# A change to a kernel

A Trainium2 kernel in raw Bass. Each change is traced through the code before it is run; then its result is given, and at the end why.

## The inputs

From the reference program:

~~~python
D_MODEL = 1024
BATCH = 1
SEQ = 1024
DEPTH = 1
DEC_BATCH = 8
DEC_SEQ = 1
PAST_LEN = 8192
PAGE_SIZE = 128
GDN_HEAD_DIM = 128
GDN_WIDTH = D_MODEL // 2
GDN_HEADS = GDN_WIDTH // GDN_HEAD_DIM
GDN_CHUNK = 64
CONV_WIDTH = 4
S5_CH_PER_GROUP = 16
S5_WIDTH = D_MODEL - GDN_WIDTH
S5_GROUPS = S5_WIDTH // S5_CH_PER_GROUP
S5_STATE = 64
MIX_WIDTH = GDN_WIDTH + S5_WIDTH
QKV_WIDTH = 3 * GDN_WIDTH
IN_COLS = QKV_WIDTH + GDN_WIDTH + 2 * GDN_HEADS + S5_WIDTH
N_EXPERTS = 16
N_EXPERT_GROUPS = 4
EXPERTS_PER_GROUP = N_EXPERTS // N_EXPERT_GROUPS
TOP_K = 2
D_EXPERT = 256
NORM_EPS = 1e-6
kernel_name = 'hymba_gdn_s5_grouped_moe_step'
~~~

The reference program's inputs, by name, type and shape:

~~~text
x_prompt: float32 [1, 1024, 1024]
x_sample: float32 [8, 1, 1024]
c_prompt: float32 [1, 1024]
c_sample: float32 [8, 1024]
state_conv: float32 [1, 8, 3, 1536]
state_gdn: float32 [1, 8, 4, 128, 128]
state_s5_re: float32 [1, 8, 32, 64]
state_s5_im: float32 [1, 8, 32, 64]
norm1_g: float32 [1, 1024]
norm2_g: float32 [1, 1024]
w_ada: float32 [1, 1024, 6144]
b_ada: float32 [1, 6144]
w_in: float32 [1, 1024, 2568]
conv_w: float32 [1, 4, 1536]
a_log: float32 [1, 4]
dt_bias: float32 [1, 4]
gdn_norm_g: float32 [1, 128]
s5_lambda_re: float32 [1, 32, 64]
s5_lambda_im: float32 [1, 32, 64]
s5_log_dt: float32 [1, 32]
s5_b_re: float32 [1, 32, 64, 16]
s5_b_im: float32 [1, 32, 64, 16]
s5_c_re: float32 [1, 32, 16, 64]
s5_c_im: float32 [1, 32, 16, 64]
s5_d: float32 [1, 512]
s5_glu_w: float32 [1, 512, 512]
s5_glu_b: float32 [1, 512]
s5_norm_g: float32 [1, 512]
w_out: float32 [1, 1024, 1024]
w_router: float32 [1024, 16]
b_router: float32 [16]
w_gate: float32 [1, 16, 1024, 256]
w_up: float32 [1, 16, 1024, 256]
w_down: float32 [1, 16, 256, 1024]
final_g: float32 [1024]
~~~

## The kernel

This version passes the check below. Parts that the changes do not touch are left out, as marked.

~~~python
from contextlib import ExitStack
import concourse.bass as bass
from concourse import mybir
ALU = mybir.AluOpType
ACT = mybir.ActivationFunctionType
AX = mybir.AxisListType
F32 = mybir.dt.float32
I32 = mybir.dt.int32
U32 = mybir.dt.uint32
P = 128
D = 1024
KD = D // P
SEQ = 1024
NT = SEQ // P
DEC = 8
T = SEQ + DEC
HEADS = 4
GW = 512
QKV = 3 * GW
MQ = QKV // P
# ... lines 21 to 24 left out
LAGS = 8
NCH = SEQ // LAGS
# ... lines 27 to 29 left out
SEG = T // 3
# ... lines 31 to 34 left out
    def did(self, ins, name=None):
        ins.then_inc(self.sem, 1)
        self.n += 1
        if name is not None:
            self.at[name] = self.n
    def wait(self, eng, name):
        eng.wait_ge(self.sem, self.at.get(name, 1))
    def drain(self, eng):
        if self.n:
            eng.wait_ge(self.sem, self.n)
def emit(nc, A, O, marks):
    ctx = ExitStack()
    def sem(name):
        return ctx.enter_context(nc.semaphore(name))
# ... lines 49 to 52 left out
    with ctx:
        sb = lambda name, shape, dt=F32: ctx.enter_context(nc.sbuf_tensor(name, shape, dt))
        ps = [ctx.enter_context(nc.psum_tensor(f"bank{i}", [P, 512], F32)) for i in range(8)]
        ident = sb("ident", [P, P])
        vecT = sb("vecT", [P, 117])
        modT = sb("modT", [P, 48, 9])
        hT = sb("hT", [P, KD, T])
        tail = sb("tail", [P, MQ, 3 + DEC])
        small = sb("small", [P, 64])
        cT = sb("cT", [P, KD, 9])
# ... lines 63 to 65 left out
        def room(flat):
            at = [0]
            def part(rows, *shape):
# ... lines 69 to 76 left out
                elif len(shape) == 3:
                    v = v.rearrange("p (a b c) -> p a b c", b=shape[1], c=shape[2])
                return v
            return part
        mid = ctx.enter_context(ExitStack())
        msb = lambda name, shape, dt=F32: mid.enter_context(nc.sbuf_tensor(name, shape, dt))
        V = msb("V", [P, GROUPS, LAGS, CH])
        Vd = msb("Vd", [DEC, GW])
# ... lines 85 to 89 left out
        Q1, Q2 = s5_room(P, 4, P), s5_room(P, 4, P)
        X0 = s5_room(P, GROUPS, DEC)
        J = s5_room(P, P)
        LC = s5_room(P, 2, GROUPS, LAGS + 1)
        LB = s5_room(P, 2, GROUPS, LAGS)
        rho, ph = s5_room(P, GROUPS), s5_room(P, 2, GROUPS)
        s5 = {n: A["s5_" + n][0] for n in ("lambda_re", "lambda_im", "log_dt", "b_re", "b_im", "c_re", "c_im", "d")}
        ROUND = 12582912.0
        mid2 = ctx.enter_context(ExitStack())
        msb = lambda name, shape, dt=F32: mid2.enter_context(nc.sbuf_tensor(name, shape, dt))
        ZO = msb("ZO", [P, 18, GW])
        Z, Og = ZO[:, 0:9, :], ZO[:, 9:18, :]
        X = ZO[:, :, :].rearrange("p i n -> p (i n)").rearrange("p (i d) -> p i d", d=D)
        gates = msb("gates", [P, 9, 8])
        qkvT = msb("qkvT", [P, MQ, T])
        upper = msb("upper", [P, P])
        neg_lo = msb("neg_lo", [P, P])
        big_up = msb("big_up", [P, P])
        bd = msb("bd", [P, 4, P])
# ... lines 109 to 115 stand in the diff
        newrows = crows[0:11, :]
        scratch = room(Og[:, :, :].rearrange("p i n -> p (i n)"))
        lamrow = scratch(GROUPS, 2, P)
        drow = scratch(GROUPS, CH)
        lr, li, dtl = (scratch(P, GROUPS) for _ in range(3))
        B1, wt = scratch(P, GROUPS, CH), scratch(P, GROUPS, CH)
# ... lines 122 to 128 stand in the diff
        w_cols = [0, 512, 1024, QKV, QKV + GW + 8]
        w_land, w_first = [sem("w_in_a"), sem("w_in_b")], sem("w_first")
        cland, vland = sem("c_land"), sem("vec_land")
        x_land = [sem(f"x_land{n}") for n in range(4)]
        ada_land = [[sem(f"ada_land{h}_{n}") for n in range(4)] for h in range(2)]
        XG = ((0, 1), (2, 3), (4, 5), (6, 7, 8))
        early = room(w_ring[:, 1].rearrange("p k n -> p (k n)"))
        crow, sq, vrow = early(9, D), early(P, D), early(117, P)
        ada_row, cP = early(P, 2, 512), early(P, KD, 32)
        A1 = Q1.rearrange("p q n -> p (q n)")[:, 0:72].rearrange("p (k n) -> p k n", k=KD)
        pickq = Q2.rearrange("p q n -> p (q n)")[:, 0:18].rearrange("p (n b) -> p n b", n=2)
        qflat = qkvT[:, :, :].rearrange("p m t -> p (m t)")
        vflat = V[:, :, :, :].rearrange("p g j c -> p (g j c)")
        w_ada = A["w_ada"][0].rearrange("(k p) n -> p k n", p=P)
        def ada_in(h, k):
            flat, at = (qflat, k) if h == 0 else (vflat, k) if k < 4 else (qflat, k + 4)
            return flat[:, at * D:(at + 1) * D].rearrange("p (n c) -> p n c", n=2)
        rows = [(A["b_ada"][0], 48), (A["norm1_g"][0], 8), (A["norm2_g"][0], 8),
                (A["conv_w"][0].rearrange("i n -> (i n)"), 48), (A["gdn_norm_g"][0], 1),
                (A["s5_norm_g"][0], 4)]
        gate_land, conv_land, conv_out = sem("gate_land"), sem("conv_land"), sem("conv_out")
        pe, act, dve, pool = steps("s2_pe"), steps("s2_act"), steps("s2_dve"), steps("s2_pool")
        with nc.Block() as block:
            @block.sync
            def _(sp):
                def load_ada(h):
                    for k in range(KD):
                        src = w_ada[:, k, 0:2 * D].rearrange("p (n h c) -> p h n c", n=2, h=2)[:, h]
                        sp.dma_start(ada_in(h, k), src).then_inc(ada_land[h][k // 2], 16)
                sp.dma_start(crow[0:1, :], A["c_prompt"]).then_inc(cland, 16)
                sp.dma_start(crow[1:9, :], A["c_sample"]).then_inc(cland, 16)
                for n, tiles in enumerate(XG):
                    for i in tiles:
                        if i < NT:
                            sp.dma_start(X[:, i, :], A["x_prompt"][0, i * P:(i + 1) * P, :]).then_inc(x_land[n], 16)
                        else:
                            sp.dma_start(X[0:DEC, NT, :], A["x_sample"].rearrange("b o d -> (b o) d")).then_inc(x_land[n], 16)
                load_ada(0)
                sp.dma_start(w_ring[:, 0, :, 0:256], w_in_v[:, :, 0:256]).then_inc(w_first, 16)
                load_ada(1)
# ... lines 169 to 175 stand in the diff
                dve.wait(sp, "hT1")
                for n, name in enumerate(("lambda_re", "lambda_im")):
                    for rep in range(2):
                        sp.dma_start(lamrow[:, n, rep * ST:(rep + 1) * ST], s5[name]).then_inc(s5_land, 16)
                sp.dma_start(dtl[:, :], s5["log_dt"].unsqueeze(0).to_broadcast([P, GROUPS])).then_inc(s5_land, 16)
                sp.dma_start(drow[:, :], s5["d"].rearrange("(g c) -> g c", c=CH)).then_inc(s5_land, 16)
                b_re, b_im = (s5[n].rearrange("g p c -> p g c") for n in ("b_re", "b_im"))
                for dst, src in ((B1[0:ST], b_re), (B1[ST:P], b_im), (B2[0:ST], b_im), (B2[ST:P], b_re)):
                    sp.dma_start(dst, src).then_inc(s5_land, 16)
                c_re, c_im = (s5[n].rearrange("(q g) c p -> (g c) q p", q=4) for n in ("c_re", "c_im"))
                for dst, src in ((crow1[:, :, 0:ST], c_re), (crow1[:, :, ST:P], c_im), (crow2[:, :, 0:ST], c_im), (crow2[:, :, ST:P], c_re)):
                    sp.dma_start(dst, src).then_inc(s5_c, 16)
                for n, name in enumerate(("state_s5_re", "state_s5_im")):
                    sp.dma_start(x0row[:, :, n * ST:(n + 1) * ST], A[name][0].rearrange("(x b) g p -> (b g) x p", x=2)).then_inc(s5_x0, 16)
                dve.wait(sp, "newrows")
                sp.dma_start(O["conv_p"][0, 0], newrows[0:3, :]).then_inc(conv_out, 16)
                sp.dma_start(O["conv_s"][0, :, 2, :], newrows[3:11, :]).then_inc(conv_out, 16)
                sp.dma_start(O["conv_s"][0, :, 0:2, :], A["state_conv"][0, :, 1:3, :]).then_inc(conv_out, 16)
                sp.wait_ge(conv_out, 48)
            @block.tensor
            def _(t):
# ... lines 197 to 199 left out
                for k in range(KD):
# ... lines 201 to 214 left out
                def ada(h):
# ... lines 216 to 220 left out
                    for k in range(KD):
                        if k % 2 == 0:
                            t.wait_ge(ada_land[h][k // 2], 32)
                        for n in range(2):
                            j = 32 * (2 * n + k % 2)
                            mm = t.matmul(ps[6][j:j + 32, :], cP[:, k, :], ada_in(h, k)[:, n, :], start=(k < 2), stop=(k >= KD - 2))
# ... lines 227 to 242 left out
                def qkv(m, s, ks):
                    q = m // 4
                    for k in ks:
                        mm = t.matmul(ps[3 * (m % 2) + s][:, 0:SEG], w_ring[:, q % 2, k, (m % 4) * P:(m % 4 + 1) * P],
                                      hT[:, k, s * SEG:(s + 1) * SEG], start=(k == 0), stop=(k == KD - 1))
                    return mm
                def modulated(h):
                    dve.wait(t, f"hT{h}")
                    act.wait(t, f"hT{h}")
                lo, hi = range(4), range(4, KD)
# ... lines 253 to 267 left out
                    for s in range(3):
                        mm = qkv(m, s, hi)
                    pe.did(mm, f"qkv{m}")
                    if m == 0:
                        dve.wait(t, "A1_1")
                        conv_state()
                for m in range(2, MQ):
                    q = m // 4
                    if m == 2:
                        t.wait_ge(w_land[0], 16)
                    elif m % 4 == 0:
                        t.wait_ge(w_land[q % 2], 16 * (q // 2 + 1))
                    act.wait(t, f"pre{m - 2}")
                    for s in range(3):
                        mm = qkv(m, s, range(KD))
                    pe.did(mm, f"qkv{m}")
                    if m % 4 == 3:
                        pe.at[f"chunk{q}"] = pe.n
                t.wait_ge(gate_land, 16)
# ... lines 287 to 293 stand in the diff
                t.wait_ge(s5_land, 16 * 10)
                t.transpose(ps[7][:, 0:GROUPS], lamrow[:, 0, :], ident[0:GROUPS, 0:GROUPS])
                t.transpose(ps[7][:, GROUPS:2 * GROUPS], lamrow[:, 1, :], ident[0:GROUPS, 0:GROUPS])
                pe.did(t.transpose(ps[7][0:CH, 64:96], drow[:, :], ident[0:GROUPS, 0:GROUPS]), "lam")
                t.wait_ge(s5_x0, 32)
                for n in range(2):
                    mm = t.transpose(ps[4][:, n * P:(n + 1) * P], x0row[:, n, :], ident[:, :])
                pe.did(mm, "x0")
                dve.wait(t, "gate_rows")
                for step in range(2):
                    q = 3 + step
                    t.wait_ge(w_land[q % 2], 16 * (q // 2 + 1))
                    for i in range(9):
                        n = P if i < NT else DEC
# ... lines 308 to 322 stand in the diff
                            dve.wait(t, "lam")
                            for q4 in range(4):
                                t.transpose(ps[5][:, q4 * P:(q4 + 1) * P], crow1[:, q4, :], ident[:, :])
                                mm = t.transpose(ps[7][:, q4 * P:(q4 + 1) * P], crow2[:, q4, :], ident[:, :])
# ... lines 327 to 333 stand in the diff
                for m in range(MQ):
                    dst = ps[4 + m // 4]
                    mm = t.transpose(dst[0:11, (m % 4) * P:(m % 4 + 1) * P], tail[:, m, :], ident[:, :])
                pe.did(mm, "newrows")
            @block.scalar
            def _(a):
                at = 0
                for v, n in rows:
                    a.dma_start(vrow[at:at + n, :], v.rearrange("(m p) -> m p", p=P)).then_inc(vland, 16)
                    at += n
                a.wait_ge(cland, 32)
                act.did(a.activation(crow[:, :], crow[:, :], ACT.Silu), "silu_c")
                dve.wait(a, "clear_ss")
                def squares(i):
                    n = P if i < NT else DEC
                    a.wait_ge(x_land[min(i // 2, 3)], 32 if i < 6 else 48)
                    act.drain(a)
                    act.did(a.activation(sq[0:n, :], X[0:n, i, :], ACT.Square, accum_out=small[0:n, i:i + 1]), f"ss{i}")
                def root(part, name):
                    dve.wait(a, "ms" + name)
                    act.did(a.activation(small[:, part], small[:, part], ACT.Sqrt), "rms" + name)
                def evict(i):
                    n = P if i < NT else DEC
                    pe.wait(a, f"xT0_{i}")
                    act.did(a.activation(hT[:, 0:4, i * P:i * P + n], ps[i % 3][:, :].rearrange("p (k n) -> p k n", k=4)[:, :, 0:n], ACT.Copy), f"ev0_{i}")
# ... lines 359 to 368 left out
                for h in range(2):
# ... lines 370 to 374 left out
                    for k in (4 * h + 1, 4 * h + 3):
                        act.did(a.activation(hT[:, k, 0:SEQ], hT[:, k, 0:SEQ], ACT.Identity, scale=A1[:, k, 0:1], bias=modT[:, k, 0:1]), f"hT{h}")
                for m in range(MQ):
# ... lines 378 to 382 left out
                    for s in range(3):
                        act.did(a.activation(pre[:, m % 2, 3 + s * SEG:3 + (s + 1) * SEG],
                                             ps[3 * (m % 2) + s][:, 0:SEG], ACT.Copy), f"pre{m}")
                    if m >= 1:
                        dve.wait(a, f"conv{m - 1}")
                        act.did(a.activation(qkvT[:, m - 1, :], qkvT[:, m - 1, :], ACT.Silu))
                dve.wait(a, f"conv{MQ - 1}")
                act.did(a.activation(qkvT[:, MQ - 1, :], qkvT[:, MQ - 1, :], ACT.Silu))
                a.wait_ge(s5_land, 16 * 10)
                act.did(a.activation(dtl[:, :], dtl[:, :], ACT.Exp), "dt")
                for b in range(18):
                    if b == 2:
                        dve.wait(a, "xre")
                        act.did(a.activation(w4[:, 2], w4[:, 0], ACT.Exp), "r1")
                        act.did(a.activation(rho[:, :], w4[:, 0], ACT.Exp, scale=float(LAGS)))
                        dve.wait(a, "red")
                        act.did(a.activation(w4[:, 3], w4[:, 1], ACT.Sin))
                        act.did(a.activation(w4[:, 4], w4[:, 1], ACT.Sin, scale=0.5), "sin")
                    elif b == 3:
                        pe.wait(a, "Q")
                        act.did(a.activation(Q1[:, :, :].rearrange("p q n -> p (q n)"), ps[5][:, :], ACT.Copy))
                        act.did(a.activation(Q2[:, :, :].rearrange("p q n -> p (q n)"), ps[7][:, :], ACT.Copy), "Q")
                        pe.wait(a, "x0")
# ... lines 406 to 411 stand in the diff
                    elif i < NT:
                        act.did(a.activation(V[:, :, i, :], ps[b % 4][:, :].rearrange("p (g c) -> p g c", c=CH), ACT.Copy), f"zu{b}")
                    else:
                        act.did(a.activation(Vd[:, :], ps[b % 4][0:n, :], ACT.Copy), f"zu{b}")
            @block.gpsimd
            def _(g):
                pool.did(g.memset(ident[:, :], 0.0))
                pool.did(g.memset(cP, 0.0), "cT0")
                pool.drain(g)
                pool.did(g.affine_select(out=ident[:, :], in_=ident[:, :], compare_op=ALU.not_equal, fill=1.0,
                                         base=0, pattern=[[-1, P]], channel_multiplier=1), "ident")
# ... lines 423 to 428 stand in the diff
                pool.did(g.memset(Z[:, NT, :], 0.0), "pad")
                pool.did(g.memset(J[:, :], 0.0))
                pool.did(g.memset(LC[:, 0, :, 0:1], 1.0))
                pool.did(g.memset(LC[:, 1, :, 0:1], 0.0))
                pool.drain(g)
                pool.did(g.affine_select(out=J[:, :], in_=J[:, :], compare_op=ALU.not_equal, fill=-1.0, base=-ST,
                                         pattern=[[-1, P]], channel_multiplier=1))
                pool.drain(g)
                pool.did(g.affine_select(out=J[:, :], in_=J[:, :], compare_op=ALU.not_equal, fill=1.0, base=ST,
                                         pattern=[[-1, P]], channel_multiplier=1), "clear")
                pool.did(g.memset(pick[:, :, :], 0.0))
# ... lines 440 to 445 stand in the diff
                pool.did(g.memset(bd[:, :, :], 1.0))
                pool.drain(g)
                pool.did(g.affine_select(out=upper[:, :], in_=upper[:, :], compare_op=ALU.is_ge, fill=0.0,
                                         base=0, pattern=[[1, P]], channel_multiplier=-1))
                pool.did(g.affine_select(out=neg_lo[:, :], in_=neg_lo[:, :], compare_op=ALU.is_ge, fill=-BIG,
                                         base=0, pattern=[[1, P]], channel_multiplier=-1))
                pool.did(g.affine_select(out=big_up[:, :], in_=big_up[:, :], compare_op=ALU.is_ge, fill=0.0,
                                         base=0, pattern=[[1, P]], channel_multiplier=-1))
                for j, b in enumerate((16, 32, 64)):
                    blocks = bd[:, j, :].rearrange("p (n b) -> p n b", b=b)
                    pool.drain(g)
                    pool.did(g.affine_select(out=blocks, in_=blocks, compare_op=ALU.is_ge, fill=0.0,
                                             base=0, pattern=[[-b, P // b], [0, b]], channel_multiplier=1))
                    pool.drain(g)
                    pool.did(g.affine_select(out=blocks, in_=blocks, compare_op=ALU.is_ge, fill=0.0,
                                             base=b - 1, pattern=[[b, P // b], [0, b]], channel_multiplier=-1))
                for j in (3, 2, 1):
                    pool.drain(g)
                    pool.did(g.tensor_tensor(bd[:, j, :], bd[:, j, :], bd[:, j - 1, :], ALU.subtract))
            @block.vector
            def _(v):
# ... lines 467 to 469 left out
                turned = ps[7][:, 0:72].rearrange("p (k n) -> p k n", k=KD)
# ... lines 471 to 482 left out
                def evict(i):
                    n = P if i < NT else DEC
                    pe.wait(v, f"xT1_{i}")
                    dve.did(v.tensor_copy(hT[:, 4:KD, i * P:i * P + n], ps[3 + i % 3][:, :].rearrange("p (k n) -> p k n", k=4)[:, :, 0:n]), f"ev1_{i}")
# ... lines 487 to 498 left out
                def modulation(h):
# ... lines 500 to 513 left out
                    for k in (4 * h, 4 * h + 2):
                        dve.did(v.tensor_scalar(hT[:, k, 0:SEQ], hT[:, k, 0:SEQ], A1[:, k, 0:1], modT[:, k, 0:1], ALU.mult, ALU.add))
                    dve.did(v.tensor_tensor(hT[:, ks, SEQ:T], hT[:, ks, SEQ:T], A1[:, ks, 1:9], ALU.mult))
                    dve.drain(v)
                    dve.did(v.tensor_tensor(hT[:, ks, SEQ:T], hT[:, ks, SEQ:T], modT[:, ks, 1:9], ALU.add), f"hT{h}")
                modulation(0)
                modulation(1)
                pe.wait(v, "conv_state")
                dve.did(v.tensor_copy(convd[:, :, :, :].rearrange("p m i b -> p m b i"),
                                      ps[7][:, 0:24 * MQ].rearrange("p (m b i) -> p m b i", m=MQ, i=3)), "conv_state")
                dve.drain(v)
                for m in range(MQ):
                    act.wait(v, f"pre{m}")
                    w = [vecT[:, CONVW + i * MQ + m:CONVW + i * MQ + m + 1] for i in range(CW)]
                    y, yd = qkvT[:, m, 0:SEQ], qkvT[:, m, SEQ:T]
                    dve.did(v.tensor_copy(tail[:, m, :], pre[:, m % 2, SEQ:3 + T]))
                    dve.did(v.tensor_scalar(yd, convd[:, m, 0, :], w[0], None, ALU.mult))
                    dve.did(v.tensor_scalar(y, pre[:, m % 2, 0:SEQ], w[0], None, ALU.mult))
                    for i in range(1, CW):
                        dve.drain(v)
                        old = convd[:, m, i, :] if i < 3 else pre[:, m % 2, 3 + SEQ:3 + T]
                        dve.did(v.scalar_tensor_tensor(out=yd, in0=old, scalar=w[i], in1=yd, op0=ALU.mult, op1=ALU.add))
                        dve.did(v.scalar_tensor_tensor(out=y, in0=pre[:, m % 2, i:i + SEQ], scalar=w[i], in1=y,
# ... lines 537 to 543 stand in the diff
                        dve.drain(v)
                    dve.did(v.tensor_tensor(out, x, y, op), name)
                def ts(out, x, c1, c2, op1, op2, name=None):
                    dve.drain(v)
                    dve.did(v.tensor_scalar(out, x, c1, c2, op1, op2) if c2 is not None else v.tensor_scalar(out, x, c1, None, op1), name)
                v.wait_ge(s5_land, 16 * 10)
                v.wait_ge(s5_c, 64)
                dve.did(v.tensor_scalar(crow1[:, :, ST:P], crow1[:, :, ST:P], -1.0, None, ALU.mult))
                dve.did(v.tensor_scalar(crow2[:, :, :], crow2[:, :, :], -1.0, None, ALU.mult), "crow")
                dve.did(v.tensor_scalar(B2[0:ST], B2[0:ST], -1.0, None, ALU.mult))
                pe.wait(v, "lam")
                dve.did(v.tensor_copy(lr[:, :], ps[7][:, 0:GROUPS]))
                dve.did(v.tensor_copy(li[:, :], ps[7][:, GROUPS:2 * GROUPS]))
                dve.did(v.tensor_copy(D16[:, :], ps[7][0:CH, 64:96]), "lam")
                act.wait(v, "dt")
                tt(w(0), lr[:, :], dtl[:, :], ALU.mult, "xre")
                tt(w(1), li[:, :], dtl[:, :], ALU.mult)
                ts(w(5), w(1), 1.0 / PI2, ROUND, ALU.mult, ALU.add)
                ts(w(5), w(5), ROUND, None, ALU.subtract, None)
# ... lines 563 to 594 left out
                for k in range(2, LAGS + 1):
# ... lines 596 to 603 left out
                for k in range(LAGS):
                    dve.did(v.tensor_copy(LB[:, :, :, k], LC[:, :, :, LAGS - 1 - k]))
# ... lines 606 to 620 left out
        s2.close()
        s3 = ctx.enter_context(ExitStack())
        t3 = lambda name, shape: s3.enter_context(nc.sbuf_tensor(name, shape, F32))
# ... lines 624 to 630 left out
        sqT = t3("sqT", [P, T])
# ... lines 632 to 640 left out
        Y, vb, kTn, at, qg, kd = (hT[:, :, :].rearrange("p k t -> p (k t)")[:, n * 1024:(n + 1) * 1024]
# ... lines 642 to 644 left out
        S = t3("S", [P, HEADS, P])
        zland = sem("zland")
        SLOTS = 2 * T // P + EXPERTS
        REGION = -(-T // P)
        BLOCKS = EXPERTS * REGION + 4
        h2_d = dram("h2_d", (T, D))
        ids_d = dram("ids_d", (BLOCKS * P, 1), I32)
        ys_d = dram("ys_d", ((SLOTS + 4) * P, D))
        ids_zero, ids_clear = s3.enter_context(nc.sbuf_tensor("ids_zero", [P, BLOCKS], I32)), sem("ids_clear")
# ... lines 654 to 657 left out
        with nc.Block() as block:
# ... lines 659 to 673 left out
            def _(g):
# ... lines 675 to 679 left out
                for c in range(NT):
# ... lines 681 to 694 left out
                    for k in range(1, 4):
                        for l in range(2):
                            if k > 1:
                                pe.wait(g, f"Z{k - 1}_{c}_{l}")
                            elif c > 0:
# ... lines 700 to 702 left out
            def _(t):
                for m in range(2 * HEADS):
                    (dve if m % 2 else act).wait(t, f"sq{m}")
                    for x in range(3):
                        mm = t.matmul(ps[2 + x][0:8, 0:SEG], pick[:, m, :], hT[:, m, x * SEG:(x + 1) * SEG], start=(m == 0), stop=(m == 2 * HEADS - 1))
# ... lines 708 to 717 left out
                def scan_step(c, l, step):
                    b = c % 2
                    bank = ps[6 + l]
                    for hh in range(2):
                        h = 2 * l + hh
                        lo, hi = bank[:, hh * P:(hh + 1) * P], bank[:, 256 + hh * P:256 + (hh + 1) * P]
                        if step == 0:
# ... lines 725 to 728 left out
                        elif step == 1:
# ... lines 730 to 739 left out
                    pe.did(mm, f"{('ks', 'u', 'o')[step]}{c}_{l}")
                def scan(c, step):
                    if c >= 0:
                        for l in range(2):
                            scan_step(c, l, step)
# ... lines 745 to 831 left out
                for step in range(3):
                    if step == 0:
                        for l in range(2):
                            dve.wait(t, f"Y3_{NT - 1}_{l}")
                    scan(NT - 1, step)
            @block.scalar
            def _(a):
                for m in range(0, 2 * HEADS, 2):
                    act.did(a.activation(hT[:, m, :], qkvT[:, m, :], ACT.Square), f"sq{m}")
# ... lines 841 to 851 left out
                for x in range(3):
                    act.did(a.activation(sqT[0:8, x * SEG:(x + 1) * SEG], ps[2 + x][0:8, 0:SEG], ACT.Copy), "ss_rows")
# ... lines 854 to 858 left out
                def scan_u(c):
                    if c >= 0:
                        for l in range(2):
                            pe.wait(a, f"u{c}_{l}")
                            act.did(a.activation(u[:, l].rearrange("p h n -> p (h n)"), ps[6 + l][:, 256:512], ACT.Copy), f"u{c}_{l}")
                def flat(x):
                    return x.rearrange("p h n -> p (h n)")
                for c in range(NT):
# ... lines 867 to 875 left out
                    for l in range(2):
                        pe.wait(a, f"kTn{c}_{l}")
                        act.did(a.activation(flat(kTn[:, b, l]), ps[3 * l + 2][:, 0:256], ACT.Copy), f"kTn{c}_{l}")
                    scan_u(c - 1)
                    for l in range(2):
                        pe.wait(a, f"N{c}_{l}")
                        act.did(a.activation(flat(N[:, l]), ps[3 * l + 2][:, 0:256], ACT.Copy), f"N{c}_{l}")
                    for l in range(2):
                        pe.wait(a, f"NL2_{c}_{l}")
                        act.did(a.activation(NL2[:, l].rearrange("p k h n -> p (k h n)"), ps[3 * l][:, :], ACT.Copy), f"NL2_{c}_{l}")
                    for l in range(2):
                        pe.wait(a, f"NL4_{c}_{l}")
                        act.did(a.activation(NL4[:, l].rearrange("p k h n -> p (k h n)"), ps[3 * l][:, :], ACT.Copy), f"NL4_{c}_{l}")
                    for l in range(2):
                        pe.wait(a, f"L8_{c}_{l}")
                        act.did(a.activation(flat(L8[:, l]), ps[3 * l][:, 0:256], ACT.Copy), f"L8_{c}_{l}")
                    for l in range(2):
                        pe.wait(a, f"X{c}_{l}")
                        act.did(a.activation(flat(Xi[:, l]), ps[3 * l + 1][:, 0:256], ACT.Copy), f"X{c}_{l}")
                    for k in range(1, 4):
                        for l in range(2):
                            pe.wait(a, f"Z{k}_{c}_{l}")
                            act.did(a.activation(flat(Zi[:, l]), ps[3 * l][:, 0:256], ACT.Copy), f"Z{k}_{c}_{l}")
                scan_u(NT - 1)
            @block.vector
            def _(v):
                v.wait_ge(hp_land, 32)
                dve.did(v.tensor_tensor(sp_t[:, 0], gates[:, :, 4:8], bc(hp[:, 0, :], [P, 9, HEADS], 1), ALU.add), "absx")
                for m in range(1, 2 * HEADS, 2):
                    dve.did(v.tensor_tensor(hT[:, m, :], qkvT[:, m, :], qkvT[:, m, :], ALU.mult), f"sq{m}")
# ... lines 906 to 998 left out
        hflat = hT[:, :, :].rearrange("p k t -> p (k t)")
        Sd = qkvT[:, 0:DEC, 0:GW].rearrange("p b (h v) -> p b h v", h=HEADS)
        Km = qkvT[0:DEC, 2 * HEADS:MQ, 0:SEQ].rearrange("p h (b n) -> p h b n", b=DEC)
# ... lines 1002 to 1010 left out
        with nc.Block() as block:
# ... lines 1012 to 1020 left out
            def _(g):
# ... lines 1022 to 1027 left out
                for h in range(HEADS):
                    for col, m in ((kcol, HEADS + h), (qcol, h)):
                        pool.did(g.tensor_tensor(col[:, h], bc(qkvT[:, m, SEQ:T], [P, DEC, DEC]), d8, ALU.mult), "cols")
            @block.scalar
            def _(a):
# ... lines 1033 to 1035 left out
                for i in range(9):
# ... lines 1037 to 1041 left out
                    act.did(a.activation(hT[:, 0:HEADS, i * P:i * P + n], ps[i % 4][:, :].rearrange("p (h n) -> p h n", h=HEADS)[:, :, 0:n],
                                         ACT.Copy, scale=vecT[:, GNG:GNG + 1]), f"oT{i}")
            @block.tensor
            def _(t):
# ... lines 1046 to 1053 left out
                for h in range(HEADS):
                    t.transpose(ps[0][0:DEC, h * P:(h + 1) * P], qkvT[:, 2 * HEADS + h, SEQ:T], ident[:, :])
                    mm = t.transpose(ps[1][0:DEC, h * P:(h + 1) * P], qkvT[:, HEADS + h, SEQ:T], ident[:, :])
# ... lines 1057 to 1085 left out
            def _(v):
                def heads(ap):
                    return ap.rearrange("p (h n) -> p h n", h=HEADS)
                sqv = qkvT[:, 0:NT, GW:2 * GW]
# ... lines 1090 to 1150 left out
        s4 = ctx.enter_context(ExitStack())
        t4 = lambda name, shape: s4.enter_context(nc.sbuf_tensor(name, shape, F32))
        y1T = t4("y1T", [P, 4, T])
        Yt = t4("Yt", [P, 9, GW])
        s4a = ctx.enter_context(ExitStack())
        t4 = lambda name, shape: s4a.enter_context(nc.sbuf_tensor(name, shape, F32))
# ... lines 1157 to 1161 left out
        W = t4("W", [P, NG, LAGS, CH])
        Wt = t4("Wt", [P, NG, LAGS + 1, CH])
        CL2 = t4("CL", [P, 2, NG, LAGS + 1, CH])
        CS2 = t4("CS", [P, 2, NG, LAGS, CH])
        BM, BS = t4("BM", [P, NG, P]), t4("BS", [P, NG, P])
        Kt = t4("Kt", [CH, NG, LAGS, CH])
        TT = t4("TT", [P, NG, LAGS, CH])
        U = t4("U", [P, NG, P])
        Ud = t4("Ud", [P, NG, 2, DEC])
        Vq = t4("Vq", [DEC, NG, 2 * LAGS - 1, CH])
# ... lines 1172 to 1175 left out
        ada_col = [y1T[:, :, :].rearrange("p k n -> p (k n)")[:, 0:KD * 512].rearrange("p (k n) -> p k n", k=KD),
                   hT[:, 4:8, :].rearrange("p k n -> p (k n)")[:, 0:KD * 512].rearrange("p (k n) -> p k n", k=KD)]
        ada_col_land = [sem("ada_col_land0"), sem("ada_col_land1")]
        ada_row = z2[:, :, :].rearrange("p g n -> p (g n)")
        cP4, pick4 = t4("cP4", [P, KD, 32]), t4("pick4", [P, 9])
# ... lines 1181 to 1187 left out
        with nc.Block() as block:
            @block.sync
            def _(sp):
                for c in range(2):
                    load_ada(sp, c)
                for q in range(4):
# ... lines 1194 to 1198 left out
                    for j in range(LAGS):
                        sp.dma_start(TT[j * CH:(j + 1) * CH, :, j:LAGS, :], Kt[:, :, 0:LAGS - j, :]).then_inc(tt_land, 16)
# ... lines 1201 to 1210 left out
            def _(g):
# ... lines 1212 to 1223 left out
                def phases(q):
# ... lines 1225 to 1230 left out
                    while w < NCH:
                        step = w.bit_length()
                        dve.wait(g, f"e{q}_{step - 1}")
# ... lines 1234 to 1238 left out
                        pool.did(g.tensor_tensor(Es[:, :, w + 1:2 * w + 1], e3[:, :, 0:w], e4[:, :, 0:w], ALU.add), f"e{q}_{step}")
                        w *= 2
                phases(0)
                for q in range(4):
                    gs, Es = slice(q * NG, (q + 1) * NG), Es2[:, q % 2]
                    for bnk in range(2):
                        dve.wait(g, f"rot{q}_{bnk}")
                        part = slice(4 * bnk, 4 * bnk + 4)
                        pool.did(g.tensor_tensor(zin[:, part], zin[:, part], z2[:, part], ALU.add), f"zin{q}_{bnk}")
# ... lines 1248 to 1255 left out
            def _(t):
                pool.wait(t, "clear")
                for q in range(4):
# ... lines 1259 to 1271 left out
                    for x in range(NG):
                        for v_ in range(2):
                            sl = slice(LAGS - 1, 2 * LAGS - 1) if v_ == 0 else slice(0, LAGS)
# ... lines 1275 to 1280 left out
                    for x in range(NG):
                        mm = t.matmul(ps[4 + x // 4][0:CH, (x % 4) * P:(x % 4 + 1) * P], Bb[:, gs[x], :],
                                      CL[:, x, 0:LAGS, :].rearrange("p k c -> p (k c)"), start=True, stop=True)
# ... lines 1284 to 1304 left out
                    for c in (2 * q, 2 * q + 1):
                        t.wait_ge(ada_col_land[c % 2], 16 * (q + 1))
                        for k in range(KD):
# ... lines 1308 to 1314 left out
                    t.wait_ge(tt_land, 16 * LAGS * (q + 1))
                    for x in range(NG):
                        dst = ps[4 + x // 4][:, (x % 4) * P:(x % 4 + 1) * P]
                        t.matmul(dst, U[:, x, :], TT[:, x].rearrange("p j c -> p (j c)"), start=True, stop=False)
                        t.matmul(dst, Zc[:, x, :], CL[:, x, 1:LAGS + 1, :].rearrange("p k c -> p (k c)"), start=False, stop=False)
# ... lines 1320 to 1338 left out
            def _(a):
                for q in range(4):
# ... lines 1341 to 1343 left out
                    for bnk in range(2):
                        src = ps[bnk][:, :].rearrange("p (g n) -> p g n", g=4)
                        part = slice(4 * bnk, 4 * bnk + 4)
                        act.did(a.activation(BM[:, part, :], src, ACT.Copy))
                        act.did(a.activation(BS[:, part, 0:ST], src[:, :, ST:P], ACT.Copy))
                        act.did(a.activation(BS[:, part, ST:P], src[:, :, 0:ST], ACT.Copy, scale=-1.0), f"BM{q}")
# ... lines 1350 to 1352 left out
                    for bnk in range(2):
                        act.did(a.activation(U[:, 4 * bnk:4 * bnk + 4, :].rearrange("p g n -> p (g n)"), ps[2 + bnk][:, :], ACT.Copy))
                    act.did(a.activation(Ud[:, :, :, :].rearrange("p g v b -> p (g v b)"), ps[6][:, 0:2 * NG * DEC], ACT.Copy), f"U{q}")
                    pe.wait(a, f"x1_{q}")
                    act.did(a.activation(X1[:, :, q * NG:(q + 1) * NG].rearrange("p b g -> p g b"),
                                         ps[7][:, 0:NG * DEC].rearrange("p (g b) -> p g b", g=NG), ACT.Copy), f"x1_{q}")
                    pool.wait(a, f"zin{q}_1")
                    for c in range(2):
                        pe.wait(a, f"ada{2 * q + c}")
                        act.did(a.activation(ada_row[:, c * 512:(c + 1) * 512], ps[4 + c][:, :], ACT.Copy), f"ada_row{q}")
                    pe.wait(a, f"yp{q}")
                    for bnk in range(2):
                        c0 = (q * NG + 4 * bnk) * CH
                        for x in range(4):
                            act.did(a.activation(Yt[:, 0:LAGS, c0 + x * CH:c0 + (x + 1) * CH],
                                                 ps[4 + bnk][:, x * P:(x + 1) * P].rearrange("p (j c) -> p j c", j=LAGS), ACT.Gelu_apprx_tanh), f"yp{q}")
                    pe.wait(a, f"y{q}")
                    act.did(a.activation(Yt[0:DEC, LAGS, q * P:(q + 1) * P], ps[6][0:DEC, 0:P], ACT.Gelu_apprx_tanh), f"yd{q}")
                pe.wait(a, "states")
                act.did(a.activation(prow[:, :], ps[0][0:GROUPS, 0:P], ACT.Copy))
                act.did(a.activation(xrow[:, :, :].rearrange("p x n -> p (x n)"), ps[1][:, 0:256], ACT.Copy), "states")
            @block.vector
            def _(v):
# ... lines 1376 to 1381 left out
                def tables(q):
# ... lines 1383 to 1392 left out
                    table(W[:, :, :, :], Wt[:, :, 0:LAGS, :], LB, Bb[:, gs, :], B2[:, gs, :], LAGS, ALU.add, f"W{q}")
# ... lines 1394 to 1397 left out
                    dve.did(v.tensor_copy(Vq[:, :, LAGS - 1, :], Vd[:, q * P:(q + 1) * P].rearrange("b (g c) -> b g c", c=CH)), f"Vq{q}")
# ... lines 1399 to 1401 left out
                    table(CL, Wt[:, :, :, :], LC, q1, q2, LAGS + 1, ALU.add, f"CL{q}")
                    table(CS, Wt[:, :, 0:LAGS, :], LC, q2, q1, LAGS, ALU.subtract, None, first=1)
# ... lines 1404 to 1407 left out
                    while wd < NCH:
                        step = wd.bit_length()
                        pool.wait(v, f"e{q}_{step - 1}")
# ... lines 1411 to 1413 left out
                        tt(Ec[:, :, wd + 1:2 * wd + 1], e1[:, :, 0:wd], e2[:, :, 0:wd], ALU.subtract, f"e{q}_{step}")
                        wd *= 2
                tables(0)
                for q in range(4):
                    gs, Ec, Es = slice(q * NG, (q + 1) * NG), Ec2[:, q % 2], Es2[:, q % 2]
                    pe.wait(v, f"K{q}")
                    if q > 0:
                        v.wait_ge(tt_land, 16 * LAGS * q)
# ... lines 1422 to 1429 left out
                    for bnk in range(2):
                        part = slice(4 * bnk, 4 * bnk + 4)
                        src, turned = (ps[x + bnk][:, :].rearrange("p (g n) -> p g n", g=4) for x in (0, 2))
                        tt(zin[:, part], src, Ec[:, part, 1:NCH + 1], ALU.mult)
                        tt(z2[:, part], turned, Es[:, part, 1:NCH + 1], ALU.mult, f"rot{q}_{bnk}")
# ... lines 1435 to 1456 left out
        w_out = sb("w_out", [P, KD, D])
        w_r = sb("w_r", [P, KD, EXPERTS])
        b_r = sb("b_r", [P, EXPERTS])
        land6, rland = sem("land6"), sem("rland")
        s5s = ctx.enter_context(ExitStack())
        t5 = lambda name, shape: s5s.enter_context(nc.sbuf_tensor(name, shape, F32))
        glu_w, glu_b = t5("glu_w", [P, 4, GW]), t5("glu_b", [P, GW])
        G = t5("G", [P, 9, GW])
        gsq = t5("gsq", [P, GW])
        g_land = sem("glu_land")
        pe, act, dve = steps("s5_pe"), steps("s5_act"), steps("s5_dve")
        with nc.Block() as block:
            @block.sync
            def _(sp):
                sp.dma_start(glu_w[:, :, :], A["s5_glu_w"][0].rearrange("(k p) n -> p k n", p=P)).then_inc(g_land, 16)
                sp.dma_start(glu_b[:, :], A["s5_glu_b"][0:1, :].to_broadcast([P, GW])).then_inc(g_land, 16)
# ... lines 1473 to 1504 left out
            def _(a):
                for i in range(9):
                    n = P if i < NT else DEC
                    pe.wait(a, f"y1T{i}")
                    act.did(a.activation(y1T[:, :, i * P:i * P + n], ps[i % 2][:, :].rearrange("p (k n) -> p k n", k=4)[:, :, 0:n], ACT.Copy), f"y1T{i}")
# ... lines 1510 to 1523 left out
            def _(v):
# ... lines 1525 to 1536 left out
                dve.did(v.tensor_scalar(small[:, 10:19], small[:, 0:9], 1.0 / GW, EPS, ALU.mult, ALU.add), "ms")
# ... lines 1538 to 1543 left out
                for i in range(9):
                    n = P if i < NT else DEC
                    pe.wait(v, f"oT{i}")
                    dst = hT[:, 4:8, i:SEQ:LAGS] if i < NT else hT[:, 4:8, SEQ:T]
# ... lines 1548 to 1550 left out
        s6 = ctx.enter_context(ExitStack())
        t6 = lambda name, shape, dt=F32: s6.enter_context(nc.sbuf_tensor(name, shape, dt))
# ... lines 1553 to 1556 left out
        A2 = r6(P, KD, 9)
        h2T = V[:, :, :, :].rearrange("p g k c -> p (g k c)")[:, 3 * D:4 * D].rearrange("p (k n) -> p k n", k=KD)
        EE = [P, 9, EXPERTS]
        wgu = w_out[:, :, :].rearrange("p k n -> p (k n)").rearrange("p (b k n) -> p b k n", b=2, k=KD)
# ... lines 1561 to 1573 left out
        cnt, before = r6(*EE), r6(P, 10, EXPERTS)
# ... lines 1575 to 1594 left out
        xT = [moe_room(P, KD, P) for p in range(2)]
# ... lines 1596 to 1620 left out
        hflat2, wflat = (x[:, :, :].rearrange("p k t -> p (k t)") for x in (hT, w_out))
# ... lines 1622 to 1664 left out
        def moe_tensor(t):
# ... lines 1666 to 1668 left out
            def transposes(it, p, s):
# ... lines 1670 to 1672 left out
                for k in range(KD):
# ... lines 1674 to 1693 left out
            def body(it):
                for p in range(2):
# ... lines 1696 to 1703 left out
                    for k in range(KD):
                        mm = t.matmul(ps[2 + p][:, :], xT[p][:, k, :], wgu[:, bass.ds(buf, 1), k, :].rearrange("p o n -> p (o n)"),
                                      start=(k == 0), stop=(k == KD - 1))
# ... lines 1707 to 1718 left out
        def moe_scalar(a):
            def out(it, p, s):
# ... lines 1721 to 1723 left out
                a.activation(yo[p][:, 0:512], ps[5][:, :], ACT.Copy).then_inc(y_half, 1)
                a.activation(yo[p][:, 512:D], ps[6][:, :], ACT.Copy).then_inc(y_sb, 1)
# ... lines 1726 to 1738 left out
            def tail(it, s):
                out(it, 1, s)
                for p in range(2):
                    a.wait_ge(y_out[p], it * 16 + 16)
                    a.activation(sg[p][:, 0:1], sg[p][:, 0:1], ACT.Copy).then_inc(silu_sb if p == 0 else y_done, 1)
# ... lines 1744 to 1808 left out
        def fin_scalar(a):
            dve.wait(a, "combine")
            def diagonals(i):
                if i >= 2:
                    fpe.wait(a, f"mix{i - 2}")
                for j in range(2):
                    fact.did(a.activation(diag[:, i % 2, j, :], ident[:, :], ACT.Copy, scale=combine[:, i, j:j + 1]), f"diag{i}")
# ... lines 1816 to 1818 left out
            for half_ in range(2):
                c = slice(half_ * 512, (half_ + 1) * 512)
                fact.did(a.activation(gt2P[:, c], ps[2 + half_][:, :], ACT.Copy))
                fact.did(a.activation(gt2D[:, c], ps[(7, 4)[half_]][0:DEC, :], ACT.Copy), "gt2")
# ... lines 1823 to 1862 left out
        with nc.Block() as block:
# ... lines 1864 to 1907 left out
            def route_T(t, i):
# ... lines 1909 to 1912 left out
                for k in range(KD):
                    mm = t.transpose(ps[4 + k // 4][:, (k % 4) * P:(k % 4) * P + n], H2[0:n, i, k * P:(k + 1) * P], ident[0:n, 0:n])
                pe.did(mm, f"h2T{i}")
            def route(t, i):
# ... lines 1917 to 1920 left out
                for k in range(KD):
                    mm = t.matmul(ps[6][0:n, 0:EXPERTS], h2T[:, k, 0:n], w_r[:, k, :], start=(k == 0), stop=(k == KD - 1))
# ... lines 1923 to 1931 left out
            def _(t):
# ... lines 1933 to 1948 left out
                for i in range(9):
                    n = P if i < NT else DEC
                    for half_ in range(2):
# ... lines 1952 to 1954 left out
                        for k in range(KD):
                            mm = t.matmul(ps[b][0:n, :], hT[:, k, i * P:i * P + n], w_out[:, k, half_ * 512:(half_ + 1) * 512], start=(k == 0), stop=(k == KD - 1))
# ... lines 1957 to 1973 left out
            def _(a):
                for b in range(6):
                    n, half_ = b // 2, b % 2
                    pe.wait(a, f"row{b}")
                    act.did(a.activation(rowsP[:, n, half_ * 512:(half_ + 1) * 512], ps[b % 4][:, :], ACT.Copy))
                    act.did(a.activation(rowsD[:, n, half_ * 512:(half_ + 1) * 512], ps[4 + b % 4][0:DEC, :], ACT.Copy), f"row{b}")
                def route_copy(i):
                    n = P if i < NT else DEC
                    pe.wait(a, f"h2T{i}")
                    for half_ in range(2):
                        act.did(a.activation(h2T[:, 4 * half_:4 * half_ + 4, 0:n],
                                             ps[4 + half_][:, :].rearrange("p (k n) -> p k n", k=4)[:, :, 0:n], ACT.Copy), f"h2T{i}")
# ... lines 1986 to 2173 left out
_OUTS = [("y_p", (1, SEQ, D)), ("y_s", (DEC, 1, D)), ("conv_p", (1, 1, CW - 1, QKV)), ("gdn_p", (1, 1, HEADS, P, P)),
         ("re_p", (1, 1, GROUPS, ST)), ("im_p", (1, 1, GROUPS, ST)), ("conv_s", (1, DEC, CW - 1, QKV)),
# ... lines 2176 to 2193 left out
~~~

## The check

Each version is built for the chip and then run in the instruction-level simulator with its race detector on. The run must end, and the outputs must be finite and agree with the reference within bounds. A version can fail by a data race, a semaphore race, a deadlock, NaN or inf, wrong values, a read of memory that it has not written, or a refusal by the build. The simulator fills memory that was never written with NaN and refuses most reads of bytes that still belong to an earlier tile. The race detector takes semaphore waits and drains, with what follows from them, as order. Queue order serves between TensorE's matmuls and transposes, except in the row-tile case below; on another engine it does not order a compute instruction's write after an earlier compute instruction's read, whatever the distance. It also counts as data races, when nothing orders them, two engines on one PSUM bank and 32-partition quadrant, reads included; two matmuls from different row tiles of one tiling mode into one bank and quadrant; and two Pool instructions in which different Q7 cores both read or both write the same 16 partitions, the cores being counted from each operand's start partition. A wait on an engine's compute instruction covers its earlier compute instructions. Most reads of SBUF or PSUM bytes last written under another tensor's name are refused, padding included.

## Change 1, to the kernel above

~~~diff
--- before.py
+++ after.py
@@ -109,7 +109,7 @@
         pick = msb("pick", [P, 8, 8])
         s2 = ctx.enter_context(ExitStack())
         w_ring = s2.enter_context(nc.sbuf_tensor("w_ring", [P, 2, KD, 512], F32))
-        w_gates = s2.enter_context(nc.sbuf_tensor("w_gates", [P, KD, 8], F32))
+        w_gates = s2.enter_context(nc.sbuf_tensor("w_gates", [P, KD, 32], F32))
         pre = s2.enter_context(nc.sbuf_tensor("pre", [P, 2, 3 + T], F32))
         convd = s2.enter_context(nc.sbuf_tensor("convd", [P, MQ, 3, DEC], F32))
         crows = s2.enter_context(nc.sbuf_tensor("crows", [3 * DEC, QKV], F32))
@@ -122,7 +122,10 @@
         crow1, crow2 = scratch(P, 4, P), scratch(P, 4, P)
         x0row = scratch(P, 2, P)
         w4 = scratch(P, 12, GROUPS)
-        gate_rows = scratch(8, T)
+        gate_rows = scratch(P, T)
+        decT = scratch(P, KD, 32)
+        P8 = pick8 = scratch(P, 8)
+        zu_part = pre[:, 0, 0:512]
         s5_land, s5_x0, s5_c = sem("s5_land"), sem("s5_x0"), sem("s5_c")
         w_in_v = A["w_in"][0].rearrange("(k p) n -> p k n", p=P)
         BIG = 1e30
@@ -169,7 +172,8 @@
                 sp.dma_start(crows[:, :], A["state_conv"][0].rearrange("b i n -> (b i) n")).then_inc(conv_land, 16)
                 sp.dma_start(w_ring[:, 0, :, 256:512], w_in_v[:, :, 256:512]).then_inc(w_land[0], 16)
                 with nc.allow_non_contiguous_dma(reason="eight gate columns"):
-                    sp.dma_start(w_gates[:, :, :], w_in_v[:, :, QKV + GW:QKV + GW + 8]).then_inc(gate_land, 16)
+                    pool.wait(sp, "w_gates")
+                    sp.dma_start(w_gates[:, :, 0:8], w_in_v[:, :, QKV + GW:QKV + GW + 8]).then_inc(gate_land, 16)
                 for q in range(1, 5):
                     pe.wait(sp, f"chunk{q - 2}" if q >= 2 else "adaT1")
                     sp.dma_start(w_ring[:, q % 2], w_in_v[:, :, w_cols[q]:w_cols[q] + 512]).then_inc(w_land[q % 2], 16)
@@ -287,7 +291,8 @@
                 act.wait(t, f"pre{MQ - 2}")
                 for x in range(3):
                     for k in range(KD):
-                        mm = t.matmul(ps[x][0:8, 0:SEG], w_gates[:, k, :], hT[:, k, x * SEG:(x + 1) * SEG], start=(k == 0), stop=(k == KD - 1))
+                        j = 32 * (k % 4)
+                        mm = t.matmul(ps[x][j:j + 32, 0:SEG], w_gates[:, k, :], hT[:, k, x * SEG:(x + 1) * SEG], start=(k < 4), stop=(k >= 4))
                 pe.did(mm, "gate_rows")
                 act.wait(t, f"pre{MQ - 1}")
                 dve.wait(t, "conv_state")
@@ -308,15 +313,19 @@
                         b = 9 * step + i
                         if b >= 4:
                             act.wait(t, f"zu{b - 4}")
-                        for k in range(KD):
-                            if i == NT:
-                                tok = hT[:, k, SEQ:T]
-                            elif step == 0:
-                                tok = hT[:, k, i * P:(i + 1) * P]
-                            else:
-                                tok = hT[:, k, i:SEQ:LAGS]
-                            mm = t.matmul(ps[b % 4][0:n, :], tok, w_ring[:, q % 2, k, :],
-                                          start=(k == 0), stop=(k == KD - 1))
+                        if i == NT:
+                            pool.wait(t, "decT")
+                            for k in range(KD):
+                                j = 32 * (k % 4)
+                                mm = t.matmul(ps[4][j:j + 32, :], decT[:, k, :], w_ring[:, q % 2, k, :], start=(k < 4), stop=(k >= 4))
+                            pe.did(mm, f"part{step}")
+                            act.wait(t, f"part{step}")
+                            mm = t.matmul(ps[b % 4][0:n, :], pick8, zu_part, start=True, stop=True)
+                        else:
+                            for k in range(KD):
+                                tok = hT[:, k, i * P:(i + 1) * P] if step == 0 else hT[:, k, i:SEQ:LAGS]
+                                mm = t.matmul(ps[b % 4][0:n, :], tok, w_ring[:, q % 2, k, :],
+                                              start=(k == 0), stop=(k == KD - 1))
                         pe.did(mm, f"zu{b}")
                         if b == 1:
                             dve.wait(t, "crow")
@@ -327,7 +336,7 @@
                             pe.did(mm, "Q")
                             for x in range(9):
                                 m = P if x < NT else DEC
-                                mm = t.transpose(ps[6][0:m, x * 8:x * 8 + 8], gate_rows[:, x * P:x * P + m], ident[0:8, 0:8])
+                                mm = t.matmul(ps[6][0:m, x * 8:x * 8 + 8], gate_rows[:, x * P:x * P + m], pick8, start=True, stop=True)
                             pe.did(mm, "gates")
                 dve.wait(t, "gates")
                 act.wait(t, "Q")
@@ -406,6 +415,9 @@
                         act.did(a.activation(X0[:, :, :].rearrange("p g (x b) -> p x b g", x=2),
                                              ps[4][:, 0:256].rearrange("p (x b g) -> p x b g", x=2, b=4), ACT.Copy), "X0")
                     i, n = b % 9, P if b % 9 < NT else DEC
+                    if i == NT:
+                        pe.wait(a, f"part{b // 9}")
+                        act.did(a.activation(zu_part, ps[4][:, :], ACT.Copy), f"part{b // 9}")
                     pe.wait(a, f"zu{b}")
                     if b < 9:
                         act.did(a.activation(Z[0:n, i, :], ps[b % 4][0:n, :], ACT.Silu), f"zu{b}")
@@ -423,6 +435,7 @@
                 pool.drain(g)
                 for n in range(2):
                     pool.did(g.tensor_tensor(pickq[:, n], ident[:, 64 * n:64 * n + 9], ident[:, 64 * n + 32:64 * n + 41], ALU.add), "pickq")
+                pool.did(g.memset(w_gates[:, :, :], 0.0), "w_gates")
                 pool.did(g.memset(gates[:, NT, :], 0.0))
                 pool.did(g.memset(pre[:, :, 0:3], 0.0))
                 pe.wait(g, "xT1_8")
@@ -440,6 +453,16 @@
                 pool.drain(g)
                 pool.did(g.affine_select(out=pick[:, :, :], in_=pick[:, :, :], compare_op=ALU.not_equal, fill=1.0,
                                          base=0, pattern=[[1, 8], [-1, 8]], channel_multiplier=0))
+                for j in range(4):
+                    pool.drain(g)
+                    if j == 0:
+                        pool.did(g.tensor_copy(P8, ident[:, 0:8]))
+                    else:
+                        pool.did(g.tensor_tensor(P8, P8, ident[:, 32 * j:32 * j + 8], ALU.add))
+                dve.wait(g, "hT1")
+                pool.did(g.memset(decT, 0.0))
+                pool.drain(g)
+                pool.did(g.tensor_copy(decT[:, :, 0:DEC], hT[:, :, SEQ:T]), "decT")
                 pool.did(g.memset(upper[:, :], 1.0))
                 pool.did(g.memset(neg_lo[:, :], 0.0))
                 pool.did(g.memset(big_up[:, :], BIG))
@@ -537,7 +560,7 @@
                                                        op0=ALU.mult, op1=ALU.add), f"conv{m}")
                 pe.wait(v, "gate_rows")
                 for x in range(3):
-                    dve.did(v.tensor_copy(gate_rows[:, x * SEG:(x + 1) * SEG], ps[x][0:8, 0:SEG]), "gate_rows")
+                    dve.did(v.tensor_copy(gate_rows[:, x * SEG:(x + 1) * SEG], ps[x][:, 0:SEG]), "gate_rows")
                 w = lambda n: w4[:, n]
                 def tt(out, x, y, op, name=None, wait=True):
                     if wait:
~~~

### Trace

1. Hunks in order.
 - `w_gates` grows from `[P, KD, 8]` to `[P, KD, 32]`.
 - `gate_rows` becomes `scratch(P, T)`. `decT` (256 floats) and `P8 = pick8` (8 floats) are carved from `scratch`, and `zu_part` is `pre[:, 0, 0:512]`.
 - SP waits for Pool's "w_gates" before the gate DMA, which now lands in columns 0:8.
 - The gate matmuls go to four column tiles of ps[0..2].
 - The z/u tile i == 8 goes through `decT`, ps[4], `zu_part` and `pick8`.
 - The `gates` transposes become matmuls with `pick8`.
 - ACT copies ps[4] to `zu_part` at b = 8 and 17.
 - Pool clears `w_gates`, then builds `P8` and `decT`.
 - DVE copies all 128 partitions of ps[x] to `gate_rows`.

2. Space. `w_gates` gains 24 * 8 * 4 = 768 bytes per partition. Lines 63 to 65 and 85 to 89 are left out, so the SBUF total cannot be formed. Inside `scratch` (Og, 9 * 512 = 4608 floats) the printed parts are lamrow 256, drow 16, lr/li/dtl 96, B1 and wt 1024, crow1/crow2 1024, x0row 256, w4 384, gate_rows 1032, decT 256 and P8 8. The sum is 4352, so both new parts fit.

3. Gate DMA against the clear. Could the memset land after the data? `pool.wait(sp, "w_gates")` precedes the DMA, and PE's `t.wait_ge(gate_land, 16)` follows it, so columns 8:32 are also ordered for PE through SP. Could SP wait for ever? The memset stands ahead of `pe.wait(g, "xT1_8")`, and the printed Pool lines before it hold only drains. Pool therefore arrives without outside help.

4. Gate matmuls. For k = 0..7, j = 0, 32, 64, 96, 0, 32, 64, 96, with start for k < 4 and stop for k >= 4. Does one start clear another group? The Trainium skill's PSUM page gives the zero region as the bank times the quadrants written, and each M = 32 output is exactly one quadrant. Each quadrant therefore adds k and k+4. All use K = 128, one row tile, so no two row tiles meet in a bank. Columns 8:32 of `w_gates` are zero, so every partition of ps[x] is written and finite.

5. DVE's copy reads ps[x][:, 0:SEG] after `pe.wait(v, "gate_rows")`, three times 344 columns = 1032. PE waits for "gate_rows" before zu0 writes ps[0]. Both sides of the bank are covered.

6. Values of `P8`: ident[:, 0:8] plus ident[:, 32j:32j+8] for j = 1, 2, 3, so P8[32j + c, c] = 1. A matmul with it sums the four partial rows. The gates output [m, 8] = gate_rows[:, m cols].T @ P8 gives the old transpose result with K split in four. Shapes agree: 128 x m against 128 x 8.

7. Where `P8` lies. It sits at Og 4344..4352, which is ZO flat 8952..8960, inside X tile 8. Pool writes it after `pe.wait(g, "xT1_8")`, so PE's reads of X tile 8 up to that transpose are over. The lines that scale X are left out. The tensor name is ZO throughout.

8. The decode tile at b = 8. `pool.wait(t, "decT")` precedes the eight matmuls into ps[4]. Pool's decT copy waits for DVE "hT1", which writes hT[:, ks, SEQ:T] for the second half, the first half being earlier on DVE. The memset is drained before the copy, and columns 8:32 stay zero. Was ps[4] free? The x0 transposes there are read by ACT at b == 3, and PE at b = 8 has waited for "zu4", which ACT does later. The "pre11" reads of ps[3..5] are covered by `act.wait(t, f"pre{MQ - 1}")`.

9. `zu_part` overwrites pre[:, 0, 0:512]. Its last DVE readers are the conv of m = 10, and ACT waits for "conv11" before its last Silu, so they are done. ACT waits for "part0", copies and signals; PE waits for that and then runs `pick8` against it into ps[0]. At b = 17 ACT's wait for "part1" covers PE's read at zu8, and PE's earlier wait for "part0" covers ACT's read of ps[4] before part1. After b = 17 the newrows transposes into ps[4] follow PE's wait for "part1". This chain holds.

10. First read of `pick8`. Which read comes first on PE? The gates block stands under `if b == 1:`, while `pool.wait(t, "decT")` is reached only when i == NT, first at b = 8. So nine matmuls read `pick8` at b = 1, seven trips before that wait. Does anything earlier order Pool's `P8` writes before PE?

11. The waits printed for PE from the gate stage to this point are gate_land, ACT "pre10" and "pre11", DVE "conv_state", s5_land, s5_x0, DVE "gate_rows", w_land, "crow" and "lam". None is on Pool. A transitive path would need DVE, ACT or SP to have waited on a Pool count past `P8`.

12. Pool's names are "cT0", "ident", "pickq", "w_gates", "pad" and "clear", all set before the `P8` loop, and "decT" after it. Pool's whole stream in this block is printed, some of it in the diff. A wait by an old name therefore stops short of `P8`, and "decT" is a new name that the unchanged hidden lines cannot be using. SP's new wait is for "w_gates", also earlier.

13. Could a hidden `pool.drain` on another engine cover it? The PE and ACT functions stand before `@block.gpsimd`, where `pool.n` is still 0 and `if self.n` emits nothing. On DVE such a drain before "hT1" would include decT, which itself waits for "hT1", a cycle that change 1 would have made. From `modulation(0)` through "crow" and "lam" the DVE lines are printed and contain no Pool wait. SP's wait list is printed in this block and contains none past "w_gates". No path remains.

14. Is it a real pair? Pool's four writes are `g.tensor_copy(P8, ident[:, 0:8])` and three `tensor_tensor` into P8. PE then reads the same 128 partitions by 8 columns. The engines have separate streams and meet only through semaphores, as the Trainium skill's architecture page states. In time Pool likely writes P8 long before b = 1, so the value may well be right. The detector counts waits and drains only, so the pair is unordered whatever the timing.

15. Remaining place: Pool neighbours. Each `P8` step follows `pool.drain(g)`, the full-partition operands start at partition 0, and the decT memset touches different bytes from P8. Operands are all SBUF, legal for Pool.

16. Weighing: flags, sums, ps[4], `zu_part` and the `w_gates` clear all close. The SBUF total stays unknown with a growth of 768 bytes. The unordered read of `pick8` by the gates matmuls at b = 1 against Pool's writes of `P8` does not depend on the schedule. The forecast is a data race reported there.

Verdict before the run: it fails with a data race (chance of passing: 7 in 100).

### Result

The version failed with a data race.

~~~text
RaceCondition: Single-core race (core 0)
READ(ZO) without proper synchronization with prior op WRITE(ZO) which is Pool instruction #25, but this READ is only synchronized with Pool instructions through #14.
Prior Instruction I-1079 :  PL TensorTensor wait:S[s2_pool]>=19 out=[dt.float32@ZO_set+8952:[[9216, 128], [1, 8]]] in=[dt.float32@ZO_set+8952:[[9216, 128], [1, 8]], dt.float32@ident_set+96:[[128, 128], [1, 8]]] op=AluOpType.add  update:S[s2_pool]++1
Current Instruction I-663 :  PE Matmult out=[dt.float32@bank6_set:[[512, 128], [1, 8]]] in=[dt.float32@ZO_set+8952:[[9216, 128], [1, 8]], dt.float32@ZO_set+7664:[[9216, 128], [1, 128]]] start_tensor_calc=True stop_tensor_calc=True tile_size=(128, 128) tile_position=(0, 0) 
~~~

## Trying a fix

Steps 10 to 12 found this fault. Pool #25 is the j == 3 add into `P8` (`ident_set+96`, `ZO_set+8952`); PE I-663 reads it as `pick8`, ordered only through Pool #14. PE needs a wait on that add before the gates matmuls; the `decT` wait comes later.

~~~diff
--- before.py
+++ after.py
@@ -335,4 +335,5 @@
                                 mm = t.transpose(ps[7][:, q4 * P:(q4 + 1) * P], crow2[:, q4, :], ident[:, :])
                             pe.did(mm, "Q")
+                            pool.wait(t, "pick8")
                             for x in range(9):
                                 m = P if x < NT else DEC
@@ -459,5 +460,5 @@
                         pool.did(g.tensor_copy(P8, ident[:, 0:8]))
                     else:
-                        pool.did(g.tensor_tensor(P8, P8, ident[:, 32 * j:32 * j + 8], ALU.add))
+                        pool.did(g.tensor_tensor(P8, P8, ident[:, 32 * j:32 * j + 8], ALU.add), "pick8")
                 dve.wait(g, "hT1")
                 pool.did(g.memset(decT, 0.0))
~~~

The name "pick8" ends at the last add, and drains order the three writes before it, so the wait covers all of `P8`. Pool needs only "xT1_8" from PE by then, so no cycle forms. No count or space changes. The `zu_part` and `decT` paths, which come later, could still hide a fault, but their waits close on the printed lines. A pass is likely. Chance of passing: 87 in 100.

The patched version passed the check.

The run confirms that the added wait closes the race on `P8` and that no second fault lay behind it in the simulator; the patched version was not run on a chip. The try says that the `zu_part` and `decT` waits close on the printed lines, but one ordering also rests on lines left out: the scaling of X tile 8, where `decT` lies, before Pool's writes there. For this one the passing run is the evidence. The patch cures the fault: PE waits for the last add and for nothing later, so every part of the change stays and no other overlap is given up. The later read of `pick8`, at b = 8, already follows the "decT" wait.

## Why change 1 failed

The rule that decides the case is the check's: only waits and drains, with what follows from them, order two engines. Before change 1 these nine instructions were transposes on `ident`, which Pool finishes at "ident", ahead of the point that PE's waits reached, so they needed no wait of their own.

The Trainium skill's architecture page calls unsynchronised access a real hazard, so a chip could read an unfinished `pick8`. Pool likely finishes long before; not run.

The trace in hindsight. The forecast before the change was run was right. Step 10 decided it, and steps 11 to 13 closed the possible orderings.

Step 13 is false in one detail: "From `modulation(0)` through "crow" and "lam" the DVE lines are printed". Lines 500 to 513, inside `modulation(h)`, are left out. The same step's argument about a drain before "hT1" covers those that run before it, and the message confirms that no path reached the write.

Step 2 left the SBUF total open and step 7 the hidden scaling of X. The patched version keeps both, and the check passed. Step 13's claim about `pool.n` rests on the order of tracing, with lines 31 to 34 unseen.

To carry over. When a change gives one matmul operand a new producer on another engine, find the first place that reads it, here the block at b = 1, and require that a wait, made directly or followed through another engine, orders the producer's last write before it; a wait placed at a later reader (b = 8) orders nothing earlier.
